# A change to a kernel

A Trainium2 kernel in raw Bass for eight cores. Each change is traced through the code before it is run; then its result is given, and at the end why.

## The inputs

From the reference program:

~~~python
D_MODEL = 1024
BATCH = 4
SEQ = 8192
DEPTH = 1
D_MIX = D_MODEL
D_CONV = D_MIX // 2
CONV_GROUPS = 8
CONV_GROUP_DIM = D_CONV // CONV_GROUPS
CONV_K_MIX = 3
DN_HEADS = 4
DN_HEAD_DIM = (D_MIX - D_CONV) // DN_HEADS
DN_QK = DN_HEADS * DN_HEAD_DIM
DN_V = DN_HEADS * DN_HEAD_DIM
CONV_K_QKV = 4
CHUNK = 64
FFN_HIDDEN = ((8 * D_MODEL // 3 + 255) // 256) * 256
N_MOD = 6
EPS = 1e-6
P_IN = 3 * D_CONV + 2 * DN_QK + 2 * DN_V + 2 * DN_HEADS
def setup_inputs(seed: int = 0) -> dict:
    key = jax.random.key(seed)
    ks = jax.random.split(key, 20)
    f32 = jnp.float32
    L, D = DEPTH, D_MODEL
    def normal(k, shape, scale):
        return jax.random.normal(k, shape, f32) * scale
    dt = jnp.exp(jax.random.uniform(ks[12], (L, DN_HEADS), f32) * (math.log(0.1) - math.log(0.001)) + math.log(0.001))
    return {
        'x': normal(ks[0], (BATCH, SEQ, D), 1.0),
        'c': normal(ks[1], (BATCH, D), 1.0),
        'w_ada': normal(ks[2], (L, D, N_MOD * D), 0.5 * D ** -0.5),
        'b_ada': normal(ks[3], (L, N_MOD * D), 0.02),
        'w_ada_final': normal(ks[4], (D, 2 * D), 0.5 * D ** -0.5),
        'b_ada_final': normal(ks[5], (2 * D,), 0.02),
        'g_norm_mix': 1.0 + normal(ks[6], (L, D), 0.1),
        'g_norm_ffn': 1.0 + normal(ks[7], (L, D), 0.1),
        'g_norm_final': 1.0 + normal(ks[8], (D,), 0.1),
        'w_in': normal(ks[9], (L, D, P_IN), D ** -0.5),
        'conv_w_mix': normal(ks[10], (L, CONV_K_MIX, D_CONV), CONV_K_MIX ** -0.5),
        'conv_w_qkv': normal(ks[11], (L, CONV_K_QKV, 2 * DN_QK + DN_V), CONV_K_QKV ** -0.5),
        'a_log': jnp.log(jax.random.uniform(ks[13], (L, DN_HEADS), f32, minval=1.0, maxval=16.0)),
        'dt_bias': dt + jnp.log(-jnp.expm1(-dt)),
        'g_conv_out': 1.0 + normal(ks[14], (L, D_CONV), 0.1),
        'g_dn_out': 1.0 + normal(ks[15], (L, DN_HEAD_DIM), 0.1),
        'w_out': normal(ks[16], (L, D_MIX, D), D_MIX ** -0.5),
        'w_gate_up': normal(ks[17], (L, D, 2 * FFN_HIDDEN), D ** -0.5),
        'w_down': normal(ks[18], (L, FFN_HIDDEN, D), FFN_HIDDEN ** -0.5),
    }
~~~

## The kernel

This version passes the check below. Parts that the changes do not touch are left out, as marked.

~~~python
import numpy as np
from contextlib import ExitStack
import concourse.bass as bass
import concourse.mybir as mybir
from concourse.bass_utils import run_bass_kernel_spmd
F32 = mybir.dt.float32
BF = mybir.dt.bfloat16
AF = mybir.ActivationFunctionType
ALU = mybir.AluOpType
AX = mybir.AxisListType
P = 128
D = 1024
TB = 512
NT = 4
PIN = 3592
HID = 2816
NHC = 22
# ... lines 18 to 20 left out
class Ev:
    def __init__(self, nc, es, name, known):
        self.sem = es.enter_context(nc.semaphore("s_" + name))
# ... lines 24 to 27 left out
    def tick(self, *key, by=1):
        self.n += by
        self.now[key] = self.n
        return self.sem, by
    def dma(self, *key):
        return self.tick(*key, by=16)
    def at(self, *key):
        return self.sem, (1 if self.known is None else self.known[key])
def bc(ap, n):
    return bass.AP(ap.tensor, ap.offset, [list(x) for x in ap.ap] + [[0, n]])
def bch(a2, n=4):
    return bass.AP(a2.tensor, a2.offset, [list(a2.ap[0]), [0, n], list(a2.ap[1])])
# ... lines 40 to 45 left out
def weave(*lists):
    at = [((i + 0.5) / len(a), n, i) for n, a in enumerate(lists) for i in range(len(a))]
    return [lists[n][i] for _, n, i in sorted(at)]
def emit(nblk_own, nblk_pre, known, counts):
# ... lines 50 to 83 left out
    x_v = [x_pre.rearrange("(n t p) d -> n p t d", t=NT, p=P)[i] for i in range(nblk_pre)]
    x_v += [x_own.rearrange("(n t p) d -> n p t d", t=NT, p=P)[i] for i in range(nblk_own)]
    out_v = out_d.rearrange("(n t p) d -> n p t d", t=NT, p=P)
    with ExitStack() as es:
        evs = []
        def ev(name):
            e = Ev(nc, es, name, known)
            evs.append(e)
            return e
# ... lines 93 to 98 left out
        identb = sb("identb", [P, P], BF)
        nidentb = sb("nidentb", [P, P], BF)
        onesb = sb("onesb", [P, 2], BF)
        cmb = sb("cmb", [P, 9, P], BF)
# ... lines 103 to 126 left out
        xin = sb("xin", [P, 2, D])
# ... lines 128 to 131 left out
        arena = sb("arena", [P, 28992])
# ... lines 133 to 140 left out
        stB = arena[:, 0:4096]
        mixT = h2T
        X = carve(4096)
        s1 = X.rearrange("p a b -> p (a b)")
        u0 = aoff[0]
        qkvp = carve(3120, BF, 12)
        ucv = carve(1040, BF, 4)
# ... lines 148 to 153 stand in the diff
        sl = arena[:, u0 + 5632:u0 + 6656].rearrange("p (a b) -> p a b", a=2)
        kT, ktok, v, M = ([carve(1024, BF), s1[:, 1024 * i:1024 * i + 1024].bitcast(BF).rearrange("p (a b) -> p a b", a=4)]
                          for i in range(4))
        qT, W, T, Q, attn = (carve(1024, BF) for _ in range(5))
        Ef = carve(1024, F32, 2)
        Erow = carve(512, F32, 4)
        vnew, vnews = carve(512, BF, 2), carve(512, BF, 2)
        S32, Sd = carve(512), carve(512)
        Sbf = carve(256, BF)
# ... lines 163 to 168 stand in the diff
            return tile[:, c, :].rearrange("p (a b) -> p a b", a=4)
        def full(b):
            return b >= nblk_pre
# ... lines 172 to 184 left out
        const_in, cmb_in, sel_in, wab_in, kw_in, vw_in = (
            ev(n) for n in ("const_in", "cmb_in", "sel_in", "wab_in", "kw_in", "vw_in"))
        stA_in, stB_in, brow_in, gfin_in = (ev(n) for n in ("stA_in", "stB_in", "brow_in", "gfin_in"))
# ... lines 188 to 194 stand in the diff
            ev(n) for n in ("setup_dve", "setup_pool", "setup_act", "crep_dve", "fold_pool", "bc_mm", "bc_dve"))
        ssx_act, rx_pool, xs_dve, xT_mm, hT_act, hT_dve = (
            ev(n) for n in ("ssx_act", "rx_pool", "xs_dve", "xT_mm", "hT_act", "hT_dve"))
        pj_mm, pj_act, pj_dve, halo_pool = (ev(n) for n in ("pj_mm", "pj_act", "pj_dve", "halo_pool"))
        ab_mm, ck_mm, ck_act, ksq_dve, ss_mm, cv_mm, v_act, kt_mm, kt_act = (
            ev(n) for n in ("ab_mm", "ck_mm", "ck_act", "ksq_dve", "ss_mm", "cv_mm", "v_act", "kt_mm", "kt_act"))
# ... lines 201 to 208 stand in the diff
            ev(n) for n in ("o_mm", "osq_act", "os_dve", "or_pool", "on_dve", "ot_mm", "ot_act"))
        h_mm, h_act, c_mm, u_dve, uh_pool, cm_mm, cm_act, gb_mm, ya_dve, ysq_act, ys_dve, yr_pool, yn_pool = (
            ev(n) for n in ("h_mm", "h_act", "c_mm", "u_dve", "uh_pool", "cm_mm", "cm_act", "gb_mm", "ya_dve", "ysq_act",
                            "ys_dve", "yr_pool", "yn_pool"))
        z_mm, z_act, op_mm, x1_dve = (ev(n) for n in ("z_mm", "z_act", "op_mm", "x1_dve"))
        fg_mm, fu_mm, fs_act, fa_dve, fd_mm, x2_dve = (
            ev(n) for n in ("fg_mm", "fu_mm", "fs_act", "fa_dve", "fd_mm", "x2_dve"))
# ... lines 216 to 270 left out
        def chunk_steps(b, skew):
            seq = [("merge1", b)] + [(s, b, lvl) for lvl in range(1, 7) for s in ("merge_y", "merge_t")]
            seq += [("st_p", b), ("st_v", b)] + ([("st_o", b)] if full(b) else []) + [("st_s", b)]
            out = []
            for slot in range(len(seq) + skew * 3):
                for c in range(NT):
                    i = slot - skew * c
                    if 0 <= i < len(seq):
# ... lines 279 to 291 stand in the diff
                    out += [("attn", b, c)]
            return out
        def norm_steps(b, f):
            n = [("norm", b, f, tt) for tt in range(NT)]
            if f == 0:
                ld = [("x_load", b, 0, tt) for tt in range(NT)]
                n = ld[:2] + [("gap",), n[0], ld[2], n[1], ld[3], ("gap",)] + n[2:]
# ... lines 299 to 306 stand in the diff
                out += [("proj", b, 0, h) for h in range(4)]
            return out + [("halo_out", b)]
        def proj_rest(b):
            out = [("z_gate", b, c) for c in range(NT)] if full(b) else []
            for j in range(4):
                out += [("proj_h", b, j), ("proj_c", b, j)]
            out += [("u_halo", b)]
            if full(b):
                for c in range(NT):
                    out += [("conv_m", b, c), ("gate_b", b, c)]
            return out
        def ffn_steps(b):
            out = [("ffn_up", b, J) for J in range(NHC)]
            return out + [("ffn_down", b, hf, G) for hf in range(2) for G in range(3)]
        def order():
            yield ("setup",)
            yield from weave([("ada", jid) for jid in range(4)], norm_steps(0, 0)[0])
            yield ("mod_pp", 0)
            yield from norm_steps(0, 0)[1]
            late = []
            for b in range(NB):
                nxt_n, nxt_T = norm_steps(b + 1, 0) if b + 1 < NB else ([], [])
                if not full(b):
                    extra = [("ada", j) for j in ada_of[b]] + [("fold", i) for i in fold_of[b]]
                    casts = [("cast", i) for i in cast_of[b]]
# ... lines 332 to 344 stand in the diff
                    continue
                p = b - 1
                ld, op = out_steps(p)
# ... lines 348 to 354 stand in the diff
            ld, op = out_steps(p)
            yield from ld + [("o_T", p, c) for c in range(NT)] + late + op
            n2, n2T = norm_steps(p, 1)
            yield from n2 + n2T + ffn_steps(p) + [("final", p, tt) for tt in range(NT)]
# ... lines 359 to 361 left out
            (0, 32), (32, 64), (64, 96), (96, 128), (128, 144), (160, 192), (192, 224), (224, 240), (256, 304), (304, 352),
            (352, 416)))
# ... lines 364 to 369 stand in the diff
            return ps[bank_of[key]][:].rearrange("p (a b) -> p a b", a=4)
        def psk(key):
            return ps[bank_of[key]]
        def pbk(key):
            return psb[bank_of[key]]
        def pe_program(pe):
# ... lines 376 to 386 left out
            def setup():
                pe.wait_ge(*setup_dve.at("id"))
# ... lines 389 to 398 left out
            def norm_T(b, f, kp):
                t = take("n" if f == 0 and b > nblk_pre + 1 else "d", ("xT", b, f, kp), (hT_act if kp % 2 == 0 else hT_dve).at(b, f, kp))
                if kp == 0:
                    pe.wait_ge(*xs_dve.at(b, f, 3))
# ... lines 403 to 441 left out
            def conv_k(b, t, h):
# ... lines 443 to 464 left out
            def sumsq(b):
# ... lines 466 to 477 left out
            def k_tok(b, c):
                take("n", ("kt", b, c), kt_act.at(b, c))
                for h in range(4):
                    pe.wait_ge(*ck_act.at(b, 1, h))
                    mm = pe.transpose(out=pbk(("kt", b, c))[:, h * P:(h + 1) * P], in_=kT[set_of(b)][:, h, c * P:(c + 1) * P],
                                      identity=identb[:])
                mm.then_inc(*kt_mm.tick(b, c))
            def scal1(b):
                t = take("n", ("gc", b), scd.at(b, "gl"))
# ... lines 487 to 493 stand in the diff
                    mm = pe.transpose(out=pbk(("rows", b))[0:48, i * P:(i + 1) * P],
                                      in_=split[:, i, :, :].rearrange("p a b -> p (a b)"), identity=identb[:])
                mm.then_inc(*rows_mm.tick(b))
            def decay(b, c):
                t = take("n", ("em", b, c), ef_act.at(b, c, 0))
                pe.wait_ge(*rows_dve.at(b))
                pe.matmul(t[:], lhsT=identb[:], rhs=bch(cmb[:, 7, :]), start=True, stop=False)
# ... lines 501 to 509 left out
            def attn_(b, c):
# ... lines 511 to 521 left out
                for h in range(4):
                    pe.wait_ge(*ck_act.at(b, 0, h))
                    mm = pe.matmul(hs(t, h), lhsT=kT[set_of(b)][:, h, c * P:(c + 1) * P], rhs=qT[:, h, c * P:(c + 1) * P],
                                   start=True, stop=True)
# ... lines 526 to 532 stand in the diff
                mm.then_inc(*t_mm.tick(b, c, 0))
# ... lines 534 to 547 stand in the diff
                    pe.wait_ge(*Q_e)
                    for h in range(4):
                        mm = pe.matmul(hs(t, h), lhsT=c4(Q, c)[:, h, :], rhs=c4(W, c)[:, h, :], start=True, stop=True)
                    mm.then_inc(*t_mm.tick(b, c, lvl))
                t = take("n", ("q", b, c, lvl), Q_act.at(b, c, lvl) if lvl < 6 else Qf_dve.at(b, c))
                if lvl == 6:
                    pe.wait_ge(*W_e)
                    pe.wait_ge(*Q_e)
                for h in range(4):
                    mm = pe.matmul(hs(t, h), lhsT=c4(W, c)[:, h, :], rhs=c4(Q, c)[:, h, :], start=True, stop=True)
                mm.then_inc(*q_mm.tick(b, c, lvl))
# ... lines 559 to 571 left out
            def st_v(b, c):
                t = take("n", ("v", b, c), vn_act.at(b, c) if full(b) else vs_dve.at(b, c))
                pe.wait_ge(*R_dve.at(b, c))
                pe.wait_ge(*Qf_dve.at(b, c))
                for h in range(4):
                    mm = pe.matmul(hs(t, h), lhsT=c4(Q, c)[:, h, :], rhs=c4(v[set_of(b)], c)[:, h, :], start=True, stop=True)
                mm.then_inc(*v_mm.tick(b, c))
# ... lines 579 to 624 left out
            def o_T(b, c):
                take("n", ("ot", b, c), ot_act.at(b, c))
                pe.wait_ge(*on_dve.at(b, c))
                pe.wait_ge(*yn_pool.at(b, c))
# ... lines 629 to 633 left out
            def out_proj(b, tt):
                pe.wait_ge(*ot_act.at(b, tt))
                for hf in range(2):
                    if tt == 0:
                        pe.wait_ge(*rin(("o", b, hf)))
# ... lines 639 to 642 left out
                    mm.then_inc(*op_mm.tick(b, tt, hf))
# ... lines 644 to 655 left out
            def ffn_down(b, hf, G):
                n = min(8, NHC - G * 8)
                pe.wait_ge(*fa_dve.at(b, G * 8 + n - 1))
                pe.wait_ge(*rin(("d", b, hf, G)))
                for tt in range(NT):
                    if G == 0:
                        take("d", ("fd", b, hf, tt), x2_dve.at(b, hf, tt))
                    for j in range(n):
                        J = G * 8 + j
                        mm = pe.matmul(psk(("fd", b, hf, tt))[:], lhsT=actT[:, J, tt * P:(tt + 1) * P],
# ... lines 666 to 672 stand in the diff
            for step, *at in steps:
                if step in do:
                    do[step](*at)
        def sync_program(sp):
            issued = [0]
            xin_free = {}
            def weights(key):
                i = slot_of[key]
                while issued[0] < min(i + NSLOT, len(plan)):
                    n = issued[0]
                    (src, nk, wd), cast, _ = plan[n]
                    if cast == "fold":
                        last = 7 if src.tensor is wout_bf.tensor else NFOLD - 1
                        sp.wait_ge(*fold_out[last % 2].at(last))
                        sp.wait_ge(*fold_out[(last - 1) % 2].at(last - 1))
                    else:
                        sp.wait_ge(*cast.at())
                    if n >= NSLOT:
                        sp.wait_ge(*plan[n - NSLOT][2]())
                    else:
                        sp.wait_ge(*before_ring(n))
                    sp.dma_start(out=ring[ring_slot(n)][:, 0:nk, 0:wd], in_=src).then_inc(*ring_in[ring_slot(n)].dma(n))
                    issued[0] += 1
            def setup():
                for out, in_ in ((cst[:], cst_d), (cTs[:], cT_d), (prm[:, c_negA:c_negA + 4], alog_d),
# ... lines 698 to 700 left out
                    sp.dma_start(out=out, in_=in_).then_inc(*const_in.dma())
            def ada(jid):
# ... lines 703 to 706 left out
                if jid >= 2:
                    sp.wait_ge(*bc_mm.at(jid - 2 if jid < 4 else jid - 1))
                sp.dma_start(out=(stB if odd else stA).rearrange("p (a b) -> p a b", a=8),
                             in_=w_d[:, c0:c0 + 512].rearrange("(k p) c -> p k c", p=P)
                             ).then_inc(*(stB_in if odd else stA_in).dma(jid))
                if kind == "gate" and half == 0:
                    sp.dma_start(out=gates[:, i, :], in_=bbc_d[:, i, :]).then_inc(*brow_in.dma("gate", i))
                    sp.wait_ge(*brow_in.at("gate", i))
                if kind == "mod" and half == 0:
                    sp.dma_start(out=modbc[:, i, :], in_=bbc_d[:, 2 + i, :]).then_inc(*brow_in.dma("mod", i))
                    sp.wait_ge(*brow_in.at("mod", i))
                    if i == 1:
                        sp.wait_ge(*bc_mm.at(3))
                        sp.dma_start(out=stB[:, 3072:4096], in_=gfin_d).then_inc(*gfin_in.dma())
# ... lines 721 to 724 left out
            def fold(i):
                if i < NFOLD:
                    sp.wait_ge(*(fold_pool.at(i - 2) if i > 1 else bc_mm.at(3)))
                    sp.dma_start(out=stB[:, (i % 2) * 1024:(i % 2) * 1024 + 1024], in_=fold_rows(i)[0]
                                 ).then_inc(*fold_in[i % 2].dma(i))
                if i:
                    n = i - 1
                    sp.wait_ge(*fold_pool.at(n))
# ... lines 733 to 743 stand in the diff
            def proj_h(b, j):
                if j == 0:
# ... lines 746 to 752 left out
            def out_proj(b, tt):
# ... lines 754 to 760 left out
            def final(b, tt):
                sp.wait_ge(*fin_pool.at(b, tt))
                sp.dma_start(out=out_v[b - nblk_pre][:, tt, :], in_=X[:, tt, :]).then_inc(*x_out[tt].dma(b))
# ... lines 764 to 769 left out
            for tt in range(NT):
                sp.wait_ge(*x_out[tt].at(NB - 1))
        def pool_program(pool):
# ... lines 773 to 776 left out
            def setup():
                pool.dma_start(out=cmb[:], in_=cmask_d).then_inc(*cmb_in.dma())
                pool.dma_start(out=sel[:], in_=sel_d).then_inc(*sel_in.dma())
                pool.dma_start(out=wab[:], in_=w_in_d[:, 3584:3592].rearrange("(k p) c -> p k c", p=P)).then_inc(*wab_in.dma())
                for i, done in ((G_K, kw_in), (G_V, vw_in)):
                    pool.dma_start(out=ring[i - G_K], in_=w_in_d[:, i * 512:(i + 1) * 512].rearrange("(k p) c -> p k c", p=P)
                                   ).then_inc(*done.dma())
# ... lines 784 to 805 left out
            def cast(i):
                rows = slice(i % 8 * P, i % 8 * P + P)
                if i < 24:
                    cols = (slice(0, 2048), slice(3072, 3584), slice(2048, 3072))[i // 8]
                    pool.dma_start(out=win_bf[rows, cols], in_=w_in_d[rows, cols]).then_inc(*cast_a.dma())
                else:
                    cols = slice(2048 * (i // 8 - 3), min(2048 * (i // 8 - 2), 2 * HID))
# ... lines 813 to 882 left out
            def gate_b(b, c):
                r = st[:, 3, c * 8:c * 8 + 8]
                pool.wait_ge(*ys_dve.at(b, c))
                pool.tensor_scalar(out=r, in0=r, scalar1=1.0 / 64, scalar2=EPS, op0=ALU.mult, op1=ALU.add
# ... lines 887 to 890 left out
                if b > nblk_pre:
                    pool.wait_ge(*ot_mm.at(b - 1, c))
# ... lines 893 to 920 stand in the diff
                elif b:
                    pool.wait_ge(*(S_dve.at("masked") if b == nblk_pre else S_dve.at(b - 1, 3)))
# ... lines 923 to 926 left out
            def o_norm(b, c):
# ... lines 928 to 934 left out
                pool.tensor_tensor(out=r, in0=r, in1=st[:, 5, c * 4:c * 4 + 4], op=ALU.add).then_inc(*or_pool.tick(b, c, 1))
                pool.wait_ge(*or_pool.at(b, c, 1))
                root(r, 4, or_pool.tick(b, c))
            def final(b, tt):
# ... lines 939 to 947 left out
                pool.tensor_tensor(out=X[:, tt, :], in0=X[:, tt, :], in1=sh_o, op=ALU.add).then_inc(*fin_pool.tick(b, tt))
# ... lines 949 to 954 left out
        def dve_program(dve):
# ... lines 956 to 959 left out
                dve.tensor_copy(out=onesb[:], in_=onesf[:, 0:2]).then_inc(*setup_dve.tick("id"))
# ... lines 961 to 1005 left out
            def norm(b, f, tt):
                src = xin[:, tt % 2, :] if f == 0 else X[:, tt, :]
                dve.wait_ge(*rx_pool.at(b, f, tt))
                dve.tensor_scalar(out=xsb[:, tt, :], in0=src, scalar1=st[:, f, 4 + tt:5 + tt], scalar2=None, op0=ALU.mult
                                  ).then_inc(*xs_dve.tick(b, f, tt))
# ... lines 1011 to 1033 left out
            def ab(b):
                t = psk(("ab", b))[:, 0:32].rearrange("p (a b) -> p a b", a=4)
                dve.wait_ge(*ab_mm.at(b))
                if b:
                    dve.wait_ge(*scd.at(b - 1, "sp"))
# ... lines 1039 to 1043 left out
            def conv_k(b, t, h):
                src = (kT[set_of(b)] if t else qT)[:, h, :]
                dst = (M[set_of(b)] if t else attn)[:, h, :]
                dve.wait_ge(*ck_act.at(b, t, h))
# ... lines 1048 to 1055 stand in the diff
            def sumsq(b):
                if full(b):
                    dve.wait_ge(*sca.at(b, "lk"))
                    if b > nblk_pre:
                        dve.wait_ge(*or_pool.at(b - 1, 3, 1))
                    dve.tensor_scalar(out=st[:, 5, 0:16], in0=psk(("ss", b))[:, 16:32], scalar1=P * EPS,
                                      scalar2=P * EPS * EPS, op0=ALU.mult, op1=ALU.add).then_inc(*scd.tick(b, "qe"))
            def scal0(b):
# ... lines 1064 to 1066 left out
                dve.scalar_tensor_tensor(out=sc[:, SPL], in0=sc[:, X32], scalar=0.0, in1=sc[:, XL], op0=ALU.max, op1=ALU.add
                                         ).then_inc(*scd.tick(b, "sp"))
                dve.wait_ge(*scd.at(b, "sp"))
                if b:
                    dve.wait_ge(*gc_mm.at(b - 1))
                else:
                    dve.wait_ge(*setup_dve.at("negA"))
                dve.tensor_tensor(out=sc[:, CG].rearrange("p (a b) -> p a b", a=4),
                                  in0=sc[:, 160:176].rearrange("p (a b) -> p a b", a=4),
                                  in1=bch(prm[:, c_negA:c_negA + 4]), op=ALU.mult).then_inc(*scd.tick(b, "g"))
            def scal1(b):
# ... lines 1078 to 1080 left out
                dve.tensor_copy(out=sc[:, GCL], in_=psk(("gc", b))[:, 0:32]).then_inc(*scd.tick(b, "gl"))
            def scal2(b):
                gc, gl, lk = sc[:, 192:208], sc[:, 208:224], sc[:, LK]
                ex, V, R1 = sc[:, EXI], sc[:, CV], sc[:, CR]
                n = 48 if full(b) else 32
                dve.wait_ge(*scd.at(b, "gl"))
                dve.wait_ge(*sca.at(b, "lk"))
                if b:
                    dve.wait_ge(*sca.at(b - 1, "ex"))
                    dve.wait_ge(*scd.at(b - 1, "split"))
                dve.scalar_tensor_tensor(out=ex[:, 0:16], in0=lk, scalar=-0.5, in1=gc, op0=ALU.mult, op1=ALU.add)
                dve.tensor_scalar(out=ex[:, 16:32], in0=sc[:, 176:192], scalar1=-1.0, scalar2=None, op0=ALU.mult)
                dve.tensor_copy(out=ex[:, 48:64], in_=gl).then_inc(*scd.tick(b, "t1"))
                dve.wait_ge(*scd.at(b, "t1"))
                dve.scalar_tensor_tensor(out=V[:, 16:32], in0=gc, scalar=-2.0, in1=ex[:, 0:16], op0=ALU.mult, op1=ALU.add
                                         ).then_inc(*scd.tick(b, "b"))
                dve.tensor_tensor(out=V[:, 0:16], in0=ex[:, 0:16], in1=ex[:, 16:32], op=ALU.add).then_inc(*scd.tick(b, "aM"))
                if full(b):
                    dve.tensor_copy(out=V[:, 32:48], in_=gc)
                dve.wait_ge(*scd.at(b, "b"))
                dve.tensor_tensor(out=ex[:, 32:48], in0=V[:, 16:32], in1=gl, op=ALU.add).then_inc(*scd.tick(b, "V"))
                dve.wait_ge(*scd.at(b, "V"))
                if b:
                    dve.wait_ge(*rows_mm.at(b - 1))
                def part(i):
                    return split[:, 0:n // 16, i, :]
                def as3(a):
                    return a[:, 0:n].rearrange("p (a b) -> p a b", a=n // 16)
                dve.tensor_copy(out=part(0), in_=as3(V)).then_inc(*scd.tick(b, "h1"))
                dve.wait_ge(*scd.at(b, "h1"))
                dve.tensor_tensor(out=as3(R1), in0=as3(V), in1=part(0), op=ALU.subtract).then_inc(*scd.tick(b, "r1"))
                dve.wait_ge(*scd.at(b, "r1"))
                dve.tensor_copy(out=part(1), in_=as3(R1)).then_inc(*scd.tick(b, "h2"))
                dve.wait_ge(*scd.at(b, "h2"))
                dve.tensor_tensor(out=as3(R1), in0=as3(R1), in1=part(1), op=ALU.subtract).then_inc(*scd.tick(b, "r2"))
                dve.wait_ge(*scd.at(b, "r2"))
                dve.tensor_copy(out=part(2), in_=as3(R1)).then_inc(*scd.tick(b, "split"))
                dve.wait_ge(*sca.at(b, "ex"))
# ... lines 1119 to 1124 stand in the diff
                                ).then_inc(*rows_dve.tick(b))
            def decay(b, c):
                i = 0 if full(b) else c % 2
                dve.wait_ge(*g_mm.at(b, c))
                dve.wait_ge(*ef_act.at(b, c, 0))
                dve.tensor_tensor(out=M[set_of(b)][:, c, :], in0=psk(("g", b, c))[:], in1=Ef[:, i, :], op=ALU.mult
                                  ).then_inc(*M_dve.tick(b, c))
            def attn_(b, c):
                dve.wait_ge(*a_mm.at(b, c))
                dve.wait_ge(*ef_act.at(b, c, 1))
                dve.tensor_tensor(out=attn[:, c, :], in0=psk(("a", b, c))[:], in1=Ef[:, 1, :], op=ALU.mult
# ... lines 1136 to 1145 stand in the diff
            def merge_t(b, c, lvl):
                if lvl < 6:
                    dve.wait_ge(*t_mm.at(b, c, lvl))
                    dve.tensor_copy(out=T[:, c, :], in_=psk(("t", b, c, lvl))[:]).then_inc(*T_dve.tick(b, c, lvl))
                else:
                    dve.wait_ge(*q_mm.at(b, c, lvl))
                    dve.wait_ge(*scd.at(b, "neg"))
                    dve.tensor_tensor(out=c4(Q, c), in0=ps3(("q", b, c, lvl)), in1=bc(col4(b, c, NBETA_), P), op=ALU.mult
                                      ).then_inc(*Qf_dve.tick(b, c))
# ... lines 1155 to 1162 left out
            def st_v(b, c):
                dve.wait_ge(*v_mm.at(b, c))
                dve.tensor_tensor(out=c4(vnews, c % 2), in0=ps3(("v", b, c)), in1=bc(col4(b, c, KD_), P), op=ALU.mult
                                  ).then_inc(*vs_dve.tick(b, c))
            def st_s(b, c):
# ... lines 1168 to 1171 left out
                elif b:
                    dve.wait_ge(*(Sb_act.at("masked") if b == nblk_pre else Sb_act.at(b - 1, 3)))
                dve.tensor_tensor(out=S32, in0=Sd, in1=ps3(("s", b, c)), op=ALU.add).then_inc(*S_dve.tick(b, c))
                if b == LP and c == 3:
                    dve.wait_ge(*Sb_act.at(b, c))
                    dve.tensor_scalar(out=S32, in0=S32, scalar1=prm[:, c_pm:c_pm + 1], scalar2=None, op0=ALU.mult
                                      ).then_inc(*S_dve.tick("masked"))
            def o_norm(b, c):
# ... lines 1180 to 1182 left out
                dve.tensor_reduce(out=st[:, 4, c * 4:c * 4 + 4], in_=osq, axis=AX.X, op=ALU.add).then_inc(*os_dve.tick(b, c))
# ... lines 1184 to 1199 left out
            def gate_b(b, c):
                dve.wait_ge(*gb_mm.at(b, c))
                dve.wait_ge(*cm_act.at(b, c))
                if c > 1:
                    dve.wait_ge(*yn_pool.at(b, c - 2))
                    dve.wait_ge(*ysq_act.at(b, c - 2))
                dve.tensor_tensor(out=ya[:, c % 2, :], in0=psk(("gb", b, c))[:], in1=cvt[:, c % 2, :], op=ALU.mult
                                  ).then_inc(*ya_dve.tick(b, c))
                dve.wait_ge(*ysq_act.at(b, c))
                if b > nblk_pre:
                    dve.wait_ge(*yn_pool.at(b - 1, c))
# ... lines 1211 to 1223 stand in the diff
                dve.wait_ge(*fs_act.at(b, J))
                dve.tensor_tensor(out=actT[:, J, :], in0=psk(("fu", b, J))[:], in1=sl[:, J % 2, :], op=ALU.mult
                                  ).then_inc(*fa_dve.tick(b, J))
            def ffn_down(b, hf, G):
                if G < 2:
                    return
                cols = slice(hf * 512, (hf + 1) * 512)
                for tt in range(NT):
                    dve.wait_ge(*fd_mm.at(b, hf, G, tt))
                    dve.wait_ge(*x1_dve.at(b, tt, hf))
                    dve.tensor_tensor(out=X[:, tt, cols], in0=psk(("fd", b, hf, tt))[:], in1=X[:, tt, cols], op=ALU.add
                                      ).then_inc(*x2_dve.tick(b, hf, tt))
            def final(b, tt):
                dve.wait_ge(*fr_pool.at(b, tt))
                if b == nblk_pre and tt == 0:
                    dve.wait_ge(*bc_dve.at("gs"))
# ... lines 1240 to 1246 stand in the diff
            for step, *at in steps:
                if step in do:
                    do[step](*at)
        def act_program(act):
# ... lines 1251 to 1257 left out
                act.wait_ge(*setup_act.at(1))
                act.activation(out=cact[:], in_=cact[:], func=AF.Exp, scale=-1.0).then_inc(*setup_act.tick("silu"))
# ... lines 1260 to 1266 stand in the diff
                if before:
                    act.wait_ge(*xT_mm.at(*before, 3))
# ... lines 1269 to 1295 left out
            def conv_k(b, t, h):
# ... lines 1297 to 1299 left out
            def conv_v(b, c):
                act.wait_ge(*cv_mm.at(b, c))
                act.activation(out=v[set_of(b)][:, c, :], in_=psk(("cv", b, c))[:], func=AF.Silu).then_inc(*v_act.tick(b, c))
            def k_tok(b, c):
# ... lines 1304 to 1306 left out
            def scal0(b):
# ... lines 1308 to 1315 left out
            def sumsq(b):
# ... lines 1317 to 1320 left out
            def scal2(b):
                act.wait_ge(*scd.at(b, "V"))
                if b > 1:
                    act.wait_ge(*scd.at(b - 2, "neg"))
                act.activation(out=scx[set_of(b)][:, 0:64], in_=sc[:, EXI], func=AF.Exp).then_inc(*sca.tick(b, "ex"))
            def decay(b, c):
# ... lines 1327 to 1334 left out
            def attn_(b, c):
# ... lines 1336 to 1340 left out
                act.activation(out=flat(Erow), in_=psk(("er", b, c))[:], func=AF.Exp).then_inc(*er_act.tick(b, c))
# ... lines 1342 to 1344 left out
                act.activation(out=Ef[:, 1, :], in_=psk(("ea", b, c))[:], func=AF.Exp).then_inc(*ef_act.tick(b, c, 1))
            def merge_y(b, c, lvl):
                if c % 2:
                    act.wait_ge(*y_mm.at(b, c, lvl))
                    act.activation(out=W[:, c, :], in_=psk(("y", b, c, lvl))[:], func=AF.Copy).then_inc(*W_act.tick(b, c, lvl))
            def merge_t(b, c, lvl):
                if lvl < 6:
                    act.wait_ge(*q_mm.at(b, c, lvl))
                    act.activation(out=Q[:, c, :], in_=psk(("q", b, c, lvl))[:], func=AF.Copy).then_inc(*Q_act.tick(b, c, lvl))
            def st_v(b, c):
                if full(b):
                    act.wait_ge(*vs_dve.at(b, c))
                    act.activation(out=vnew[:, c % 2, :], in_=psk(("v", b, c))[:], func=AF.Copy).then_inc(*vn_act.tick(b, c))
            def st_s(b, c):
                act.wait_ge(*S_dve.at(b, c))
                act.activation(out=Sbf, in_=S32, func=AF.Copy).then_inc(*Sb_act.tick(b, c))
                if b == LP and c == 3:
                    act.wait_ge(*S_dve.at("masked"))
                    act.activation(out=Sbf, in_=S32, func=AF.Copy).then_inc(*Sb_act.tick("masked"))
            def o_norm(b, c):
                act.wait_ge(*o_mm.at(b, c))
                act.wait_ge(*(os_dve.at(b, c - 1) if c else qd_dve.at(b, 3)))
                act.activation(out=flat(osq), in_=psk(("o", b, c))[:], func=AF.Square).then_inc(*osq_act.tick(b, c))
            def proj_h(b, j):
                act.wait_ge(*h_mm.at(b, j))
                if full(b):
                    if j > 1:
                        act.wait_ge(*u_dve.at(b, j - 2))
                    act.activation(out=hcb[:, j % 2, :], in_=psk(("h", b, j))[:], func=AF.Copy).then_inc(*h_act.tick(b, j))
                else:
                    if j == 0:
                        act.wait_ge(*bc_dve.at("red", 11))
                    act.activation(out=Erow[:, j, :], in_=psk(("h", b, j))[:, 0:P], func=AF.Copy).then_inc(*h_act.tick(b, j))
            def conv_m(b, c):
# ... lines 1379 to 1384 stand in the diff
                act.activation(out=cvt[:, c % 2, :], in_=ya[:, c % 2, :], func=AF.Square).then_inc(*ysq_act.tick(b, c))
            def z_gate(b, c):
                act.wait_ge(*z_mm.at(b, c))
                act.activation(out=zs[:, c, :], in_=psk(("z", b, c))[:], func=AF.Silu).then_inc(*z_act.tick(b, c))
# ... lines 1389 to 1392 left out
            def ffn_up(b, J):
                act.wait_ge(*fg_mm.at(b, J))
                if J > 1:
                    act.wait_ge(*fa_dve.at(b, J - 2))
                elif b + 1 < NB:
                    act.wait_ge(*yn_pool.at(b + 1, 3))
                    act.wait_ge(*ys_dve.at(b + 1, 3))
                act.activation(out=sl[:, J % 2, :], in_=psk(("fg", b, J))[:], func=AF.Silu).then_inc(*fs_act.tick(b, J))
# ... lines 1401 to 1491 left out
def kernel(**inputs):
# ... lines 1493 to 1497 left out
    B, S_, _ = inputs['x'].shape
# ... lines 1499 to 1504 left out
~~~

## The check

Each version is built for the chip and then run in the instruction-level simulator with its race detector on. The run must end, and the outputs must be finite and agree with the reference within bounds. A version can fail by a data race, a semaphore race, a deadlock, NaN or inf, wrong values, a read of memory that it has not written, or a refusal by the build. The simulator fills memory that was never written with NaN and refuses most reads of bytes that still belong to an earlier tile. The race detector takes semaphore waits and drains, with what follows from them, as order. Queue order serves between TensorE's matmuls and transposes, except in the row-tile case below; on another engine it does not order a compute instruction's write after an earlier compute instruction's read, whatever the distance. It also counts as data races, when nothing orders them, two engines on one PSUM bank and 32-partition quadrant, reads included; two matmuls from different row tiles of one tiling mode into one bank and quadrant; and two Pool instructions in which different Q7 cores both read or both write the same 16 partitions, the cores being counted from each operand's start partition. A wait on an engine's compute instruction covers its earlier compute instructions. Most reads of SBUF or PSUM bytes last written under another tensor's name are refused, padding included.

## Change 1, to the kernel above

~~~diff
--- before.py
+++ after.py
@@ -148,6 +148,7 @@
         hcb = carve(1024, F32, 2)
         cvt = carve(1024, F32, 2)
         ya = carve(1024, F32, 2)
+        xr = arena[:, u0 + 5184:u0 + 7232].rearrange("p (a b) -> p a b", a=2)
         gates = arena[:, u0 + 4160:u0 + 6208].rearrange("p (a b) -> p a b", a=2)
         crep = arena[:, u0 + 6208:u0 + 7232].rearrange("p (a b) -> p a b", a=8)
         actT = arena[:, u0:u0 + 5632].bitcast(BF).rearrange("p (a b) -> p a b", a=NHC)
@@ -163,6 +164,10 @@
         osq = Erow
         tmp = Erow
         assert aoff[0] <= 28992, aoff[0]
+        def xtile(f, tt):
+            return xin[:, tt % 2, :] if f == 0 or tt < 2 else xr[:, tt % 2, :]
+        def xev(f, tt):
+            return xin_in[tt % 2 if f == 0 or tt < 2 else tt]
         def set_of(b):
             return 0 if b >= nblk_pre else (nblk_pre - b) % 2
         def c4(tile, c):
@@ -188,7 +193,7 @@
         fold_in = [ev("fold0_in"), ev("fold1_in")]
         fold_out = [ev("fold0_out"), ev("fold1_out")]
         cast_a, cast_g = ev("cast_a"), ev("cast_g")
-        xin_in = [ev("xin0_in"), ev("xin1_in")]
+        xin_in = [ev("xin%d_in" % i) for i in range(4)]
         x_out = [ev("x%d_out" % i) for i in range(NT)]
         ring_in = [ev("ring%d_in" % i) for i in range(NSLOT)]
         setup_dve, setup_pool, setup_act, crep_dve, fold_pool, bc_mm, bc_dve = (
@@ -201,8 +206,8 @@
         sca, scd, gc_mm, rows_mm, rows_dve = (ev(n) for n in ("sc_act", "sc_dve", "gc_mm", "rows_mm", "rows_dve"))
         em_mm, ef_act, g_mm, M_dve, er_mm, er_act, ea_mm, a_mm, attn_dve, qd_dve = (
             ev(n) for n in ("em_mm", "ef_act", "g_mm", "M_dve", "er_mm", "er_act", "ea_mm", "a_mm", "attn_dve", "qd_dve"))
-        Ml_pool, Q1_pool, y_mm, t_mm, q_mm, W_act, W_dve, T_dve, Q_act, Qf_dve = (
-            ev(n) for n in ("Ml_pool", "Q1_pool", "y_mm", "t_mm", "q_mm", "W_act", "W_dve", "T_dve", "Q_act", "Qf_dve"))
+        Ml_pool, Ml_dve, Q1_dve, y_mm, t_mm, q_mm, W_act, W_dve, T_dve, Q_act, Qf_dve = (
+            ev(n) for n in ("Ml_pool", "Ml_dve", "Q1_dve", "y_mm", "t_mm", "q_mm", "W_act", "W_dve", "T_dve", "Q_act", "Qf_dve"))
         p_mm, R_dve, v_mm, vs_dve, vn_act, ds_mm, Sd_pool, S_dve, Sb_act = (
             ev(n) for n in ("p_mm", "R_dve", "v_mm", "vs_dve", "vn_act", "ds_mm", "Sd_pool", "S_dve", "Sb_act"))
         o_mm, osq_act, os_dve, or_pool, on_dve, ot_mm, ot_act = (
@@ -279,13 +284,13 @@
                         s = seq[i]
                         out.append((s[0], s[1], c) + s[2:])
             return out
-        def prep_steps(b):
+        def prep_steps(b, beside):
             out = [("conv_k", b, 1, h) for h in range(4)]
             out += [("conv_v", b, c) for c in range(NT)]
             if full(b):
                 out += [("conv_k", b, 0, h) for h in range(4)]
-            out += [("k_tok", b, c) for c in range(NT)]
-            out += [("sumsq", b), ("scal0", b), ("scal1", b), ("scal2", b)]
+            k = [("k_tok", b, c) for c in range(NT)]
+            out += [("sumsq", b), ("scal0", b), k[0], k[1], ("scal1", b), k[2], ("scal2", b), k[3]] + beside + [("rows", b)]
             for c in range(NT):
                 out += [("decay", b, c)]
                 if full(b):
@@ -299,8 +304,7 @@
             return n, [("norm_T", b, f, kp) for kp in range(4)]
         def out_steps(p):
             ld = [("x_load", p, 1, tt) for tt in range(NT)]
-            op = [("out_proj", p, tt) for tt in range(NT)]
-            return ld[:2], [op[0], ld[2], op[1], ld[3]] + op[2:]
+            return ld, [("out_proj", p, tt) for tt in range(NT)]
         def proj_kv(b):
             out = [("halo_in", b)] + [("proj", b, 1, h) for h in range(4)] + [("proj", b, 2, h) for h in range(4)] + [("ab", b)]
             if full(b) or b == LP:
@@ -332,13 +336,13 @@
                     if NADA - 1 in ada_of[b]:
                         extra.insert(len(ada_of[b]), ("mod_pp", 1))
                     rest = proj_rest(b) if b == LP else []
-                    A = weave(proj_kv(b) + rest + prep_steps(b) + nxt_T, extra + [("gap",)], casts + [("gap",)], nxt_n + [("gap",)] * 2)
+                    A = weave(proj_kv(b) + rest + prep_steps(b, nxt_T), extra + [("gap",)], casts + [("gap",)], nxt_n + [("gap",)] * 2)
                     yield from weave(A, late) if late else A
                     late = chunk_steps(b, 3)
                     continue
                 first = b == nblk_pre
                 if first:
-                    A = proj_kv(b) + weave(proj_rest(b), prep_steps(b))
+                    A = proj_kv(b) + weave(proj_rest(b), prep_steps(b, []))
                     yield from weave(A, late)
                     yield from weave(chunk_steps(b, 3), nxt_n + nxt_T)
                     late = []
@@ -348,7 +352,7 @@
                 yield from ld + weave(proj_kv(b), [("o_T", p, c) for c in range(NT)] + late)
                 n2, n2T = norm_steps(p, 1)
                 yield from op + n2
-                yield from weave(proj_rest(b) + n2T, prep_steps(b))
+                yield from weave(proj_rest(b) + n2T, prep_steps(b, []))
                 yield from weave(ffn_steps(p), chunk_steps(b, 3), [("gap",)] * 3 + nxt_n + [("gap",)] * 2 + nxt_T)
                 late = [("final", p, tt) for tt in range(NT)]
             p = NB - 1
@@ -364,6 +368,8 @@
         S1_, BETA_, KD_, EGL_, NS1_, NBETA_ = (16 * i for i in range(6))
         def col4(b, c, at):
             return scx[set_of(b)][:, at + 4 * c:at + 4 * c + 4]
+        def masked(b, c, lvl):
+            return (Ml_pool if c % 2 else Ml_dve).at(b, c, lvl)
         def hs(t, h):
             return t[:, h * P:(h + 1) * P]
         def ps3(key):
@@ -487,7 +493,7 @@
                 pe.wait_ge(*scd.at(b, "g"))
                 pe.matmul(t[:, 0:16], lhsT=Uf, rhs=sc[:, CG], start=True, stop=True)
                 pe.matmul(t[:, 16:32], lhsT=onesf, rhs=sc[:, CG], start=True, stop=True).then_inc(*gc_mm.tick(b))
-            def scal2(b):
+            def rows(b):
                 take("n", ("rows", b), rows_dve.at(b))
                 pe.wait_ge(*scd.at(b, "split"))
                 for i in range(3 if full(b) else 2):
@@ -526,7 +532,7 @@
                 mm.then_inc(*a_mm.tick(b, c))
             def merge1(b, c):
                 t = take("n", ("t", b, c, 0), T_dve.at(b, c, 0))
-                pe.wait_ge(*Ml_pool.at(b, c, 0))
+                pe.wait_ge(*masked(b, c, 0))
                 pe.matmul(t[:], lhsT=identb[:], rhs=bch(nidentb[:]), start=True, stop=False)
                 for h in range(4):
                     mm = pe.matmul(hs(t, h), lhsT=c4(W, c)[:, h, :], rhs=identb[:], start=False, stop=h == 3)
@@ -534,14 +540,14 @@
             def merge_y(b, c, lvl):
                 t = take("n", ("y", b, c, lvl), (W_act if c % 2 else W_dve).at(b, c, lvl))
                 pe.matmul(t[:], lhsT=identb[:], rhs=bch(identb[:]), start=True, stop=False)
-                pe.wait_ge(*Ml_pool.at(b, c, lvl))
+                pe.wait_ge(*masked(b, c, lvl))
                 pe.wait_ge(*T_dve.at(b, c, lvl - 1))
                 for h in range(4):
                     mm = pe.matmul(hs(t, h), lhsT=c4(W, c)[:, h, :], rhs=c4(T, c)[:, h, :], start=False, stop=h == 3)
                 mm.then_inc(*y_mm.tick(b, c, lvl))
             def merge_t(b, c, lvl):
                 W_e = (W_act if c % 2 else W_dve).at(b, c, lvl)
-                Q_e = Q_act.at(b, c, lvl - 1) if lvl > 1 else Q1_pool.at(b, c)
+                Q_e = Q_act.at(b, c, lvl - 1) if lvl > 1 else Q1_dve.at(b, c)
                 if lvl < 6:
                     t = take("n", ("t", b, c, lvl), T_dve.at(b, c, lvl))
                     pe.wait_ge(*W_e)
@@ -666,7 +672,7 @@
                                        rhs=rtile(("d", b, hf, G))[:, j, :], start=(J == 0), stop=(J == NHC - 1))
                     mm.then_inc(*fd_mm.tick(b, hf, G, tt))
             do = {"setup": setup, "ada": ada, "norm_T": norm_T, "proj": proj, "ab": ab, "conv_k": conv_k, "conv_v": conv_v,
-                  "sumsq": sumsq, "k_tok": k_tok, "scal1": scal1, "scal2": scal2, "decay": decay, "attn": attn_,
+                  "sumsq": sumsq, "k_tok": k_tok, "scal1": scal1, "rows": rows, "decay": decay, "attn": attn_,
                   "merge1": merge1, "merge_y": merge_y, "merge_t": merge_t, "st_p": st_p, "st_v": st_v, "st_o": st_o,
                   "st_s": st_s, "proj_h": proj_h, "proj_c": proj_c, "conv_m": conv_m, "gate_b": gate_b, "z_gate": z_gate,
                   "o_T": o_T, "out_proj": out_proj, "ffn_up": ffn_up, "ffn_down": ffn_down}
@@ -733,11 +739,16 @@
                     sp.dma_start(out=fold_rows(n)[1], in_=stB[:, 2048 + (n % 2) * 512:2560 + (n % 2) * 512].bitcast(BF)
                                  ).then_inc(*fold_out[n % 2].dma(n))
             def x_load(b, f, tt):
-                s_ = tt % 2
-                if s_ in xin_free:
-                    sp.wait_ge(*xin_free[s_])
-                xin_free[s_] = xs_dve.at(b, 0, tt) if f == 0 else x1_dve.at(b, tt, 1)
-                sp.dma_start(out=xin[:, s_, :], in_=x_v[b][:, tt, :]).then_inc(*xin_in[s_].dma(b, f, tt))
+                if f and tt > 1:
+                    sp.wait_ge(*yn_pool.at(b, 3))
+                    sp.wait_ge(*ys_dve.at(b, 3))
+                    if b > nblk_pre:
+                        sp.wait_ge(*fa_dve.at(b - 1, NHC - 1))
+                else:
+                    if tt % 2 in xin_free:
+                        sp.wait_ge(*xin_free[tt % 2])
+                    xin_free[tt % 2] = xs_dve.at(b, 0, tt) if f == 0 else x1_dve.at(b, tt, 1)
+                sp.dma_start(out=xtile(f, tt), in_=x_v[b][:, tt, :]).then_inc(*xev(f, tt).dma(b, f, tt))
             def proj(b, t, h):
                 if h == 0 and (full(b) or t == 0):
                     weights(("pj", b, t))
@@ -893,28 +904,29 @@
                 pool.tensor_tensor(out=yn[:, c, :].rearrange("p (a b) -> p a b", a=8),
                                    in0=ya[:, c % 2, :].rearrange("p (a b) -> p a b", a=8), in1=bc(r, 64), op=ALU.mult
                                    ).then_inc(*yn_pool.tick(b, c))
-            def merge1(b, c):
-                if b == 0 and c == 0:
+            def mask_free(b, c, lvl):
+                if lvl == 0:
+                    if b:
+                        pool.wait_ge(*q_mm.at(b - 1, c, 6))
+                elif lvl == 1:
+                    pool.wait_ge(*t_mm.at(b, c, 0))
+                    pool.wait_ge(*Q1_dve.at(b, c))
+                else:
+                    pool.wait_ge(*q_mm.at(b, c, lvl - 1))
+            def merge_mask(b, c, lvl):
+                if c % 2 == 0:
+                    return
+                if b == 0 and lvl == 0:
                     pool.wait_ge(*cmb_in.at())
-                    pool.wait_ge(*setup_dve.at("id"))
-                pool.wait_ge(*M_dve.at(b, c))
-                if b:
-                    pool.wait_ge(*q_mm.at(b - 1, c, 6))
-                pool.tensor_tensor(out=c4(W, c), in0=c4(M[set_of(b)], c), in1=bch(cmb[:, 0, :]), op=ALU.mult
-                                   ).then_inc(*Ml_pool.tick(b, c, 0))
-                pool.wait_ge(*Ml_pool.at(b, c, 0))
-                if b:
-                    pool.wait_ge(*v_mm.at(b - 1, c))
-                pool.tensor_tensor(out=c4(Q, c), in0=c4(W, c), in1=bch(identb[:]), op=ALU.subtract
-                                   ).then_inc(*Q1_pool.tick(b, c))
-            def merge_y(b, c, lvl):
-                if lvl > 1:
-                    pool.wait_ge(*q_mm.at(b, c, lvl - 1))
-                else:
-                    pool.wait_ge(*t_mm.at(b, c, 0))
-                    pool.wait_ge(*Q1_pool.at(b, c))
+                if lvl == 0:
+                    pool.wait_ge(*M_dve.at(b, c))
+                mask_free(b, c, lvl)
                 pool.tensor_tensor(out=c4(W, c), in0=c4(M[set_of(b)], c), in1=bch(cmb[:, lvl, :]), op=ALU.mult
                                    ).then_inc(*Ml_pool.tick(b, c, lvl))
+            def merge1(b, c):
+                merge_mask(b, c, 0)
+            def merge_y(b, c, lvl):
+                merge_mask(b, c, lvl)
             def st_p(b, c):
                 if c:
                     pool.wait_ge(*S_dve.at(b, c - 1))
@@ -1048,8 +1060,10 @@
                 if t and h == 0 and b:
                     if full(b) and b > nblk_pre:
                         dve.wait_ge(*Ml_pool.at(b - 1, 3, 6))
+                        dve.wait_ge(*Ml_dve.at(b - 1, 2, 6))
                     elif b > 1:
                         dve.wait_ge(*Ml_pool.at(b - 2, 3, 6))
+                        dve.wait_ge(*Ml_dve.at(b - 2, 2, 6))
                 if t == 0 and h == 0 and b > nblk_pre:
                     dve.wait_ge(*o_mm.at(b - 1, 3))
                 dve.tensor_tensor(out=dst, in0=src, in1=src, op=ALU.mult).then_inc(*ksq_dve.tick(b, t, h))
@@ -1119,6 +1133,8 @@
                 x_ = scx[set_of(b)]
                 dve.tensor_scalar(out=x_[:, 64:96], in0=x_[:, 0:32], scalar1=-1.0, scalar2=None, op0=ALU.mult
                                   ).then_inc(*scd.tick(b, "neg"))
+            def rows(b):
+                n = 48 if full(b) else 32
                 dve.wait_ge(*rows_mm.at(b))
                 dve.tensor_copy(out=rowsT[:, 0:n // 16, :],
                                 in_=pbk(("rows", b))[0:48, 0:n * 8].rearrange("p (a b) -> p a b", a=n // 16)
@@ -1136,10 +1152,35 @@
                                   ).then_inc(*attn_dve.tick(b, c))
                 qc = qT[:, :, c * P:(c + 1) * P]
                 dve.tensor_tensor(out=qc, in0=qc, in1=Erow, op=ALU.mult).then_inc(*qd_dve.tick(b, c))
+            def mask_free(b, c, lvl):
+                if lvl == 0:
+                    if b:
+                        dve.wait_ge(*q_mm.at(b - 1, c, 6))
+                elif lvl == 1:
+                    dve.wait_ge(*t_mm.at(b, c, 0))
+                    dve.wait_ge(*Q1_dve.at(b, c))
+                else:
+                    dve.wait_ge(*q_mm.at(b, c, lvl - 1))
+            def merge_mask(b, c, lvl):
+                if c % 2:
+                    return
+                if b == 0 and lvl == 0:
+                    dve.wait_ge(*cmb_in.at())
+                if lvl == 0:
+                    dve.wait_ge(*M_dve.at(b, c))
+                mask_free(b, c, lvl)
+                dve.tensor_tensor(out=c4(W, c), in0=c4(M[set_of(b)], c), in1=bch(cmb[:, lvl, :]), op=ALU.mult
+                                  ).then_inc(*Ml_dve.tick(b, c, lvl))
             def merge1(b, c):
+                merge_mask(b, c, 0)
+                dve.wait_ge(*masked(b, c, 0))
+                if b:
+                    dve.wait_ge(*v_mm.at(b - 1, c))
+                dve.tensor_tensor(out=c4(Q, c), in0=c4(W, c), in1=bch(identb[:]), op=ALU.subtract).then_inc(*Q1_dve.tick(b, c))
                 dve.wait_ge(*t_mm.at(b, c, 0))
                 dve.tensor_copy(out=T[:, c, :], in_=psk(("t", b, c, 0))[:]).then_inc(*T_dve.tick(b, c, 0))
             def merge_y(b, c, lvl):
+                merge_mask(b, c, lvl)
                 if c % 2 == 0:
                     dve.wait_ge(*y_mm.at(b, c, lvl))
                     dve.tensor_copy(out=W[:, c, :], in_=psk(("y", b, c, lvl))[:]).then_inc(*W_dve.tick(b, c, lvl))
@@ -1211,13 +1252,13 @@
                 dve.tensor_reduce(out=st[:, 3, c * 8:c * 8 + 8], in_=cvt[:, c % 2, :].rearrange("p (a b) -> p a b", a=8), axis=AX.X,
                                   op=ALU.add).then_inc(*ys_dve.tick(b, c))
             def out_proj(b, tt):
-                dve.wait_ge(*xin_in[tt % 2].at(b, 1, tt))
+                dve.wait_ge(*xev(1, tt).at(b, 1, tt))
                 if b > nblk_pre:
                     dve.wait_ge(*x_out[tt].at(b - 1))
                 for hf in range(2):
                     cols = slice(hf * 512, (hf + 1) * 512)
                     dve.wait_ge(*op_mm.at(b, tt, hf))
-                    dve.tensor_tensor(out=X[:, tt, cols], in0=psk(("op", b, tt, hf))[:], in1=xin[:, tt % 2, cols], op=ALU.add
+                    dve.tensor_tensor(out=X[:, tt, cols], in0=psk(("op", b, tt, hf))[:], in1=xtile(1, tt)[:, cols], op=ALU.add
                                       ).then_inc(*x1_dve.tick(b, tt, hf))
             def ffn_up(b, J):
                 dve.wait_ge(*fu_mm.at(b, J))
@@ -1240,7 +1281,7 @@
                 dve.scalar_tensor_tensor(out=X[:, tt, :], in0=X[:, tt, :], scalar=st[:, 2, 4 + tt:5 + tt], in1=gs_o,
                                          op0=ALU.mult, op1=ALU.mult).then_inc(*fin_dve.tick(b, tt))
             do = {"setup": setup, "ada": ada, "mod_pp": mod_pp, "norm": norm, "norm_T": norm_T, "proj": proj, "ab": ab,
-                  "conv_k": conv_k, "sumsq": sumsq, "scal0": scal0, "scal1": scal1, "scal2": scal2, "decay": decay, "attn": attn_,
+                  "conv_k": conv_k, "sumsq": sumsq, "scal0": scal0, "scal1": scal1, "scal2": scal2, "rows": rows, "decay": decay, "attn": attn_,
                   "merge1": merge1, "merge_y": merge_y, "merge_t": merge_t, "st_p": st_p, "st_v": st_v, "st_s": st_s,
                   "st_o": o_norm, "proj_c": proj_c, "gate_b": gate_b, "out_proj": out_proj, "ffn_up": ffn_up,
                   "ffn_down": ffn_down, "final": final}
@@ -1260,7 +1301,7 @@
             def norm(b, f, tt):
                 src = xin[:, tt % 2, :] if f == 0 else X[:, tt, :]
                 if f == 0:
-                    act.wait_ge(*xin_in[tt % 2].at(b, 0, tt))
+                    act.wait_ge(*xev(0, tt).at(b, 0, tt))
                 else:
                     act.wait_ge(*x1_dve.at(b, tt, 1))
                 before = norm_before(b, f)
@@ -1379,6 +1420,8 @@
                 act.wait_ge(*cm_mm.at(b, c))
                 if c > 1:
                     act.wait_ge(*ys_dve.at(b, c - 2))
+                elif b > nblk_pre:
+                    act.wait_ge(*x1_dve.at(b - 1, 3, 1))
                 act.activation(out=cvt[:, c % 2, :], in_=psk(("cm", b, c))[:], func=AF.Copy).then_inc(*cm_act.tick(b, c))
             def gate_b(b, c):
                 act.wait_ge(*ya_dve.at(b, c))
~~~

### Trace

1. Hunks in order.
- `xr`: a view of arena words u0+5184..7232.
- `xtile`/`xev`: tt 2 and 3 of f=1 loads go to `xr`, on four `xin_in` semaphores.
- `Ml_dve`, `Q1_dve`: new events; `Q1_pool` goes.
- `prep_steps(b, beside)`: k_tok is spread out, `beside` goes before a new step `rows`.
- `out_steps`: all four loads come first.
- `order`: `nxt_T` becomes `beside` in the pre-blocks; `[]` elsewhere.
- `masked`: picks Pool for odd c, DVE for even c.
- PE: `scal2` becomes `rows`; merge waits use `masked` and `Q1_dve`.
- SP: `x_load` gets new waits.
- Pool/DVE: merge masks are split by c parity, and Q1 moves to DVE.
- DVE: conv_k waits, `rows`, out_proj source.
- ACT: norm wait, conv_m wait.

2. Layout of `xr`. After u0 come qkvp 3120 and ucv 1040, so hcb is u0+4160..5184, cvt 5184..6208, ya 6208..7232. `xr` slot 0 is cvt and slot 1 is ya, each [P, 1024] fp32. It also meets `actT` (u0..5632, 256 words per J, so J=20 and 21 in 5184..5632) and `sl` (5632..6656).

3. Merge split. Is W overwritten too early? At level 0 the mask waits `q_mm.at(b - 1, c, 6)`. At level 1 it waits `t_mm.at(b, c, 0)` and `Q1_dve.at(b, c)`, the two readers of the level-0 W. Later levels wait `q_mm.at(b, c, lvl - 1)`, the last reader of W at that level. Q1 waits `masked(b, c, 0)` before reading W, including its own engine's write, which the Trainium skill's VectorE page requires because queue order alone does not make a same-engine read-after-write safe. Q is free after `v_mm.at(b - 1, c)`. On DVE, merge1 writes W and then Q, and only then waits for t_mm; PE needs only the mask for t_mm. There is no cycle here. conv_k's reuse of M waits on both the odd c=3 and the even c=2 last masks; skew 3 makes those the last of each parity.

4. `rows`. PE waits `scd.at(b, "split")`, and DVE's `rows` then waits rows_mm. scal2 of b+1 waits `rows_mm.at(b - 1)` in its own numbering, which is earlier. This holds.

5. `beside`. Can norm_T for block b+1 now come before the norm steps that feed it? Formerly `nxt_T` stood at the end of list 0. Counting list 0 for a pre-block that is neither full nor LP:
- proj_kv is 1+4+4+1+1 (halo_out) = 11.
- prep: conv_k 4, conv_v 4; then sumsq, scal0, k, k, scal1, k, scal2, k = 8; beside 4; rows 1; decay 4.

That totals 36. norm_T kp=0 has index 27 and weave position 27.5/36 = 0.764. kp=1 is at 28.5/36 = 0.792.

6. The norm list is `nxt_n + [("gap",)] * 2`. For f=0, n is ld0, ld1, gap, n0, ld2, n1, ld3, gap, n2, n3, ten entries; with two gaps it is 12. n3 has index 9 and position 9.5/12 = 0.792. n2 is at 8.5/12 = 0.708. So the order is n2, norm_T kp 0, ..., then norm_T kp 1 and n3 in a tie, which `sorted` breaks by list number: list 0 first. Both kp 0 and kp 1 stand before `("norm", b+1, 0, 3)`. The `extra`, `casts` and `late` lists do not change this relative order.

7. Does that order block the engines? PE at norm_T kp 0 does `pe.wait_ge(*xs_dve.at(b, f, 3))`, so its transposes need the scaled fourth tile. xs_dve of tt=3 comes from DVE's norm step, which waits `rx_pool.at(b, f, tt)`, and rx_pool follows the ACT sum of squares `ssx_act` of the same norm step. Consumers of xT: `(hT_act if kp % 2 == 0 else hT_dve).at(b, f, kp)`, so ACT evacuates kp 0 and DVE kp 1.
- ACT meets norm_T kp 0 at 0.764 and must wait for xT_mm of kp 0.
- PE issues that only after xs_dve(b+1, 0, 3).
- That needs ACT's norm tt=3 at 0.792, behind the blocked wait in ACT's own queue, and likewise DVE's norm tt=3 behind its norm_T kp 1.

This is a closed cycle of ACT → PE → DVE → ACT. The bodies of ACT's and DVE's norm_T are left out; that they wait for the transposes follows from their being the evacuators of that bank.

8. Which blocks? The old list put kp 0 at 32.5/36 = 0.903, after n3, so the passing order was sound. For b=LP, list 0 is 15+9+25 = 49, kp 0 at 40.5/49 = 0.827, after n3, also sound. The cycle needs a pre-block other than LP. nblk_pre's value is left out, but `set_of` alternates over pre-blocks, waits such as `elif b > 1: ... at(b - 2, 3, 6)` exist for them, and two cores per 8192-token batch give about eight blocks of 512 before the own half. So it is met at b=0.

9. `x_load` for tt 2 and 3. Is actT still being read? The waits are `yn_pool.at(b, 3)`, `ys_dve.at(b, 3)` and `fa_dve.at(b - 1, NHC - 1)`. These cover ya, cvt and the `sl` reads. ffn_down(b-1, 1, G=2) on PE reads actT J=16..21, and J 20 and 21 meet xr words 5184..5632. None of those waits names fd_mm. Loads 0 and 1 wait xs_dve(b+1, 0, 2 and 3), at 12.5/19 = 0.66 or earlier in that weave, before ffn_down at 0.80 and after. `weights` for key i waits at most on the consumer of i-1, that is G=1. So the last matmuls' reads appear unordered with the DMA: a possible data race, in own blocks, much later.

10. conv_m's added wait `x1_dve.at(b - 1, 3, 1)` covers cvt before ACT writes it, and gate_b's `cm_act` wait carries it to ya. out_proj reads `xtile(1, tt)` after its own `xev` semaphore. These close.

11. Weighing. The cycle of step 7 is fixed by program order, certain on every schedule, and stands in the first pre-block. The xr/actT race of step 9 needs the run to reach the second own block. The forecast is a deadlock, with the data race as the second candidate.

Verdict before the run: it deadlocks (chance of passing: 4 in 100).

### Result

The version deadlocked.

~~~text
DeadlockException: Deadlock detected!
simulate(): machine quiescent with 5 timeline(s) still parked — deadlock:
  Core 0: DVE waits for PE, PE waits for DVE.
  Core 0: DVE is stuck at I-28327 (EventSemaphore, just before kernel.py:1033): s_xT_mm (Sem138) is 4 and must be >= 6. PE I-406 (Matmult, kernel.py:412) would add 1, but comes 8 instructions after I-398, where PE is stuck; 91 more instructions would add to it.
  Core 0: PE is stuck at I-398 (EventSemaphore, just before kernel.py:412): s_xs_dve (Sem137) is 7 and must be >= 8. DVE I-28332 (TensorScalarPtr, kernel.py:1021) would add 1, but comes 5 instructions after I-28327, where DVE is stuck; 88 more instructions would add to it.
  Core 0: SP is stuck at I-24789 (EventSemaphore, just before kernel.py:751): s_xs_dve (Sem137) is 7 and must be >= 8. DVE I-28332 (TensorScalarPtr, kernel.py:1021) would add 1, but comes 5 instructions after I-28327, where DVE is stuck; 88 more instructions would add to it.
  Core 0: ACT is stuck at I-34638 (EventSemaphore, just before kernel.py:1325): s_xT_mm (Sem138) is 4 and must be >= 5. PE I-406 (Matmult, kernel.py:412) would add 1, but comes 8 instructions after I-398, where PE is stuck; 91 more instructions would add to it.
  Core 0: PL is stuck at I-26028 (EventSemaphore, just before kernel.py:848): s_ssx_act (Sem135) is 7 and must be >= 8. ACT I-34645 (Activation, kernel.py:1313) would add 1, but comes 7 instructions after I-34638, where ACT is stuck; 88 more instructions would add to it.
~~~

## Trying a fix

Steps 5 to 7 found this: PE waits for s_xs_dve 8, block 1's fourth tile, while ACT and DVE wait for s_xT_mm 5 and 6, kp 0 and 1. The norm list must end before norm_T. Step 9's actT reads need the fd_mm wait.

~~~diff
--- before.py
+++ after.py
@@ -337,5 +337,5 @@
                         extra.insert(len(ada_of[b]), ("mod_pp", 1))
                     rest = proj_rest(b) if b == LP else []
-                    A = weave(proj_kv(b) + rest + prep_steps(b, nxt_T), extra + [("gap",)], casts + [("gap",)], nxt_n + [("gap",)] * 2)
+                    A = weave(proj_kv(b) + rest + prep_steps(b, nxt_T), extra + [("gap",)], casts + [("gap",)], nxt_n + [("gap",)] * 3)
                     yield from weave(A, late) if late else A
                     late = chunk_steps(b, 3)
@@ -744,5 +744,5 @@
                     sp.wait_ge(*ys_dve.at(b, 3))
                     if b > nblk_pre:
-                        sp.wait_ge(*fa_dve.at(b - 1, NHC - 1))
+                        sp.wait_ge(*fd_mm.at(b - 1, 1, 2, 3))
                 else:
                     if tt % 2 in xin_free:
~~~

A third gap puts the fourth norm at 9.5/13 = 0.731, before norm_T kp 0 at 27.5/36 = 0.764; in LP kp 0 stands at 0.827. The new fd_mm wait covers every actT read and, through PE's own wait, fa_dve; its weights are issued earlier on SP, so it closes no cycle. The remaining risk is a hidden race in the moved masks, k_tok or rows, whose left-out waits cannot be checked. Chance of passing: 80 in 100.

The patched version passed the check.

The run bears out the order: the deadlock is gone. The third gap cures it and keeps both `beside` and the weave, but the order still rests on list lengths, with 0.731 before 0.764; entries added before the fourth norm, or steps added to list 0 behind norm_T, could undo it. The `fd_mm` hunk makes the `xr` loads wait for the last down matmuls, giving up that overlap; no run tested it alone, so its need is not proven by a message. The patched version was not run on a chip.

## Why change 1 failed

The deciding rule comes from the code: in the in-order streams of ACT and DVE the fourth norm must precede the `norm_T` steps, where these engines wait for the transposes that need it. Every engine walks one step list, and `weave` sorts only by `(i + 0.5) / len(a)`, knowing no dependence; a tie goes to the lower list number. Before the change `nxt_T` ended list 0, which protected this order.

A chip would hang as well: the Trainium skill's page on hangs lists unsatisfiable semaphore waits as a cause.

The trace in hindsight. The forecast was right. Steps 5 to 7 decided it, with counts that recount correctly. Step 7 relied on left-out `norm_T` bodies for the ACT and DVE waits; the message confirms them and names the shorter DVE–PE pair.

Step 8 is false in "32.5/36 = 0.903": the earlier list had no `rows` entry, so 35 entries, and kp 0 stood at 31.5/35 = 0.900. Its conclusion stands: that is still after `norm` tt 3. Its pre-block count was a guess; the counts 4 and 7 place the stop at block 1's norm inside block 0's weave.

Step 9's data race was never shown by a run, since the deadlock came first. The patched version excludes it: `sp.wait_ge(*fd_mm.at(b - 1, 1, 2, 3))` replaces the `fa_dve` wait.

To carry over. When steps are moved within a list of a proportional weave, or a list's length changes, recompute the positions, ties included, of each consumer that this shifts, or whose producers it shifts, against its producers in the other lists. A consumer placed first on an engine that also runs the producer blocks that engine.
